# A change to a kernel

A Trainium2 kernel in Tile. Each change is traced through the code before it is run; then its result is given, and at the end why.

## The inputs

From the reference program:

~~~python
D_MODEL = 1024
BATCH = 1
SEQ = 2048
DEPTH = 1
HEAD_DIM = 128
N_ATTN_HEADS = D_MODEL // HEAD_DIM
D_ATTN = N_ATTN_HEADS * HEAD_DIM
D_LRU = D_MODEL
N_LRU_BLOCKS = 8
LRU_BLOCK = D_LRU // N_LRU_BLOCKS
CONV_WIDTH = 4
LRU_C = 8.0
D_MIX = D_ATTN + D_LRU
D_PLE = 256
Q_BLOCK = 128
RMS_EPS = 1e-6
D_IN = 4 * D_ATTN + N_ATTN_HEADS + 2 * D_LRU
SPLIT_POINTS = [D_ATTN, 2 * D_ATTN, 3 * D_ATTN, 3 * D_ATTN + N_ATTN_HEADS,
                4 * D_ATTN + N_ATTN_HEADS, 4 * D_ATTN + N_ATTN_HEADS + D_LRU]
kernel_name = "hymba_fox_rglru_sandwich_ple"
_drawn_inputs = setup_inputs
def setup_inputs(seed: int = 0) -> dict:
    key = jax.random.key(seed)
    ks = jax.random.split(key, 24)
    f32 = jnp.float32
    nrm = lambda k, shape, s: jax.random.normal(k, shape, f32) * s
    x = jax.random.normal(ks[0], (BATCH, SEQ, D_MODEL), f32)
    p = jax.random.normal(ks[1], (DEPTH, BATCH, SEQ, D_PLE), f32)
    w_in = nrm(ks[2], (DEPTH, D_MODEL, D_IN), D_MODEL ** -0.5)
    b_f = jnp.linspace(1.0, 6.0, N_ATTN_HEADS, dtype=f32)[None, :] + nrm(ks[3], (DEPTH, N_ATTN_HEADS), 0.1)
    pre_gain = 1.0 + nrm(ks[4], (DEPTH, D_MODEL), 0.05)
    post_gain = 1.0 + nrm(ks[5], (DEPTH, D_MODEL), 0.05)
    conv_w = nrm(ks[6], (DEPTH, CONV_WIDTH, D_LRU), CONV_WIDTH ** -0.5)
    conv_b = nrm(ks[7], (DEPTH, D_LRU), 0.01)
    w_rgate = nrm(ks[8], (DEPTH, N_LRU_BLOCKS, LRU_BLOCK, LRU_BLOCK), LRU_BLOCK ** -0.5)
    b_rgate = nrm(ks[9], (DEPTH, D_LRU), 0.01)
    w_igate = nrm(ks[10], (DEPTH, N_LRU_BLOCKS, LRU_BLOCK, LRU_BLOCK), LRU_BLOCK ** -0.5)
    b_igate = nrm(ks[11], (DEPTH, D_LRU), 0.01)
    a_pow = jax.random.uniform(ks[12], (DEPTH, D_LRU), f32, minval=0.9, maxval=0.999)
    a0 = a_pow ** (1.0 / LRU_C)
    lru_lambda = jnp.log(a0) - jnp.log1p(-a0)
    attn_out_gain = 1.0 + nrm(ks[13], (DEPTH, D_ATTN), 0.05)
    lru_out_gain = 1.0 + nrm(ks[14], (DEPTH, D_LRU), 0.05)
    w_out = nrm(ks[15], (DEPTH, D_MIX, D_MODEL), D_MIX ** -0.5)
    w_ple = nrm(ks[16], (DEPTH, D_PLE, D_MODEL), D_PLE ** -0.5)
    ple_gain = 1.0 + nrm(ks[17], (DEPTH, D_MODEL), 0.05)
    w_ple_gate = nrm(ks[18], (DEPTH, D_MODEL, D_MODEL), D_MODEL ** -0.5)
    b_ple_gate = nrm(ks[19], (DEPTH, D_MODEL), 0.01)
    return {"x": x, "p": p, "w_in": w_in, "b_f": b_f, "pre_gain": pre_gain,
            "post_gain": post_gain, "conv_w": conv_w, "conv_b": conv_b,
            "w_rgate": w_rgate, "b_rgate": b_rgate, "w_igate": w_igate, "b_igate": b_igate,
            "lru_lambda": lru_lambda, "attn_out_gain": attn_out_gain, "lru_out_gain": lru_out_gain,
            "w_out": w_out, "w_ple": w_ple, "ple_gain": ple_gain,
            "w_ple_gate": w_ple_gate, "b_ple_gate": b_ple_gate}
def setup_inputs(seed=0):
    import zlib
    import numpy as np
    out = dict(_drawn_inputs(seed))
    spreads = {}
    factors = {'b_rgate': 61.208,
     'b_igate': 43.314,
     'ple_gain': 3.1,
     'b_ple_gate': 21.596,
     'attn_out_gain': 2.972,
     'lru_out_gain': 3.2}
    for name, (base, spread) in spreads.items():
        noise = np.random.default_rng([zlib.crc32(name.encode()), seed]).standard_normal(out[name].shape)
        drawn = base * np.exp(spread * noise) if base else spread * noise
        out[name] = __import__('jax').numpy.asarray(drawn.astype(out[name].dtype))
    for name, factor in factors.items():
        out[name] = (out[name] * factor).astype(out[name].dtype)
    return out
~~~

## The kernel

This version passes the check below. Parts that the changes do not touch are left out, as marked.

~~~python
from contextlib import ExitStack
import concourse.bass as bass
import concourse.tile as tile
from concourse import bass_utils, mybir
from concourse.masks import make_identity
from concourse._compat import with_exitstack
F32 = mybir.dt.float32
F32R = mybir.dt.float32r
AF = mybir.ActivationFunctionType
ALU = mybir.AluOpType
PSUM = bass.MemoryType.PSUM
DRAM = bass.MemoryType.DRAM
P = 128
S = 2048
D = 1024
NH = 8
KD = D // P
TB = S // P
NCH = S // 512
EPS = 1e-6
BIG = 3.0e38
QSCALE = 128.0 ** -0.5
LEAD = 3
AHEAD = 3
PS = 431
THB = 4
NPRE = 5
NL = 4
PRE, CW, CB, BR, BI, LAM, AG, LG, BF = 0, 8, 40, 48, 56, 64, 72, 80, 88
class Ctx:
    pass
def f32(ap):
    return ap.bitcast(F32)
def split(nc, src, hi, lo, eh, el):
    if eh == "act":
        nc.scalar.activation(hi, src, AF.Copy)
    elif eh == "dve":
        nc.vector.tensor_copy(hi, src)
    else:
        nc.gpsimd.tensor_copy(hi, src)
    eng = nc.vector if el == "dve" else nc.gpsimd
    eng.tensor_tensor(out=lo, in0=src, in1=f32(hi), op=ALU.subtract)
def mm3(nc, out, ws, xs, start, stop):
    wh, wl = ws
    xh, xl = xs
    nc.tensor.matmul(out, lhsT=wh, rhs=xh, start=start, stop=False)
    nc.tensor.matmul(out, lhsT=wh, rhs=xl, start=False, stop=False)
    nc.tensor.matmul(out, lhsT=wl, rhs=xh, start=False, stop=stop)
@with_exitstack
def hymba_kernel(ctx: ExitStack, tc: tile.TileContext, x, xT, pT, w_t, w_v3, w_v4, w_o, w_ple, w_pg,
                 w_gates, vecs, rows, mgrp, out):
    nc = tc.nc
    const = ctx.enter_context(tc.tile_pool(name="const", bufs=1))
    dram = ctx.enter_context(tc.tile_pool(name="dram", bufs=1, space=DRAM))
    kT_d = dram.tile([NH, P, S], F32, name="kT_d")
    qT_d = dram.tile([NH, P, S], F32, name="qT_d")
    gT_d = dram.tile([NH, P, S], F32, name="gT_d")
    v_d = dram.tile([NH, P, TB, P], F32, name="v_d")
    ya_d = dram.tile([NH, P, S], F32, name="ya_d")
    yl_d = dram.tile([NH, P, S], F32, name="yl_d")
    e_d = dram.tile([S, D], F32, name="e_d")
    m_d = dram.tile([S, D], F32, name="m_d")
    nb_d = dram.tile([4, NH, S], F32, name="nb_d")
    r_d = dram.tile([NH * 4, 512], F32, name="r_d")
    vec = const.tile([P, 89], F32, name="vec")
    nc.scalar.dma_start(out=vec, in_=vecs)
    ident = const.tile([P, P], F32, name="ident")
    make_identity(nc, ident)
    onesq = const.tile([P, P], F32, name="onesq")
    nc.gpsimd.memset(onesq, 1.0)
    cmask = const.tile([P, P], F32, name="cmask")
# ... lines 72 to 74 left out
    mhalf = const.tile([P, 16], F32, name="mhalf")
    nc.gpsimd.memset(mhalf, -0.5)
    tiny = const.tile([P, 1], F32, name="tiny")
    nc.scalar.activation(tiny, mhalf[:, 0:1], AF.Copy, scale=-(2.0 ** -99))
    two = const.tile([P, 16], F32, name="two")
    nc.gpsimd.memset(two, 2.0)
    sp4 = const.tile([P, NH], F32, name="sp4")
    rstd_a = const.tile([P, TB], F32, name="rstd_a")
    rstd_l = const.tile([P, TB], F32, name="rstd_l")
    def log1p_exp_neg_abs(o, a, pool, n):
        t = pool.tile([P, n], F32, name="l1t", bufs=1)
# ... lines 86 to 88 left out
        y = pool.tile([P, n], F32, name="l1y", bufs=1)
# ... lines 90 to 102 left out
    def rsqrt_small(o, ss, pool, n):
        t = pool.tile([P, n], F32, name=f"rs{n}", bufs=2)
        nc.vector.tensor_scalar(t, ss, 1.0 / D, EPS, ALU.mult, ALU.add)
        nc.gpsimd.tensor_tensor(out=o, in0=t, in1=mhalf[:, :n], op=ALU.pow)
    def channel_sums(o, acc, t0, t1, bank):
        for t in range(t0, t1, 4):
            b = bank()
            for i in range(4):
                nc.tensor.transpose(b[:, i * P:(i + 1) * P], acc[:, (t + i) * P:(t + i + 1) * P], ident)
            nc.vector.tensor_reduce(out=o[:, t:t + 4], in_=b.rearrange("p (a c) -> p a c", a=4),
                                    axis=mybir.AxisListType.X, op=ALU.add)
    def pool_(stack, name, bufs=1, side="left", space=None):
        kw = {"side": side} if space is None else {"side": side, "space": space}
        return stack.enter_context(tc.tile_pool(name=name, bufs=bufs, reuse_waits="tile", **kw))
    p1 = ctx.enter_context(ExitStack())
    ps1 = ctx.enter_context(ExitStack())
    kvA_stack = ctx.enter_context(ExitStack())
    xp = pool_(p1, "xp")
    xh, xl = [], []
    for c in range(NCH):
        xh.append(xp.tile([P, KD, 512], F32R, name=f"xh{c}"))
        xl.append(xp.tile([P, KD, 512], F32R, name=f"xl{c}"))
    rx = xp.tile([P, S], F32, name="rx")
    rs_x = xp.tile([P, TB], F32, name="rs_x")
    ps = pool_(ps1, "ps1", 8, space=PSUM)
    def bank():
        return ps.tile([P, 512], F32, name="bank", bufs=6)
    def sbank():
        return ps.tile([P, 512], F32, name="sbank", bufs=2)
    def load_wv(pool, j):
        n = 264 if j == 3 else 256
        src = w_v4 if j == 3 else w_v3[j]
        wh = pool.tile([P, KD, 264], F32R, name="wvh")
        wl = pool.tile([P, KD, 264], F32R, name="wvl")
        yield wh, wl
        for q in range(4):
            ks = slice(2 * q, 2 * q + 2)
            wf = pva.tile([P, 2, 264], F32, name="wvf", bufs=3)
            nc.sync.dma_start(out=wf[:, :, :n], in_=src[:, ks])
            split(nc, wf[:, :, :n], wh[:, ks, :n], wl[:, ks, :n], "act", "dve")
            yield
    def all_wv(pool, j):
        steps = load_wv(pool, j)
        w = next(steps)
        for _ in steps:
            pass
        return w
    def project_v(w, j, t2s=range(8)):
        n = 264 if j == 3 else 256
        wh, wl = w
        for t2 in t2s:
            vo = pva.tile([P, 2, 256], F32, name="vo", bufs=2)
# ... lines 155 to 167 left out
    with ExitStack() as pv:
        pva = pool_(pv, "pva", side="right")
        pvb = pool_(pv, "pvb", side="right")
        zf = pvb.tile([P, NH, TB], F32, name="zf")
        with ExitStack() as p0:
            blocks = []
            pe = pool_(p0, "pe", 2, side="right")
            for t0, n in ((0, 256), (256, 256), (512, 512), (1024, 512), (1536, 512)):
# ... lines 176 to 183 left out
                if o == 0:
                    xk = [pe.tile([P, 2, 512], F32, name="xf", bufs=4) for _ in range(4)]
# ... lines 186 to 203 left out
                ss = pe.tile([P, 4], F32, name="ss")
                for i in range(nb):
                    xr = pe.tile([P, D], F32, name="xr", bufs=2)
# ... lines 207 to 211 left out
                for i in range(nb):
                    bs = slice(i * P, (i + 1) * P)
                    dg = pe.tile([P, P], F32, name="dg0")
# ... lines 215 to 227 left out
        w1 = all_wv(pva, 1)
        b = sbank()
        nc.tensor.transpose(b[:, :P], zf.rearrange("p h t -> p (h t)"), ident)
        lsn = cw_.tile([P, P], F32, name="lsn")
        za = cw_.tile([P, P], F32, name="za")
        zz = cw_.tile([P, P], F32, name="zz")
# ... lines 234 to 237 left out
        w2 = all_wv(pvb, 2)
# ... lines 239 to 244 left out
        mg = cw_.tile([P, 4, P], F32, name="mg")
        nc.sync.dma_start(out=mg, in_=mgrp.rearrange("g k m -> k g m"))
        for g in range(4):
            b = sbank()
            nc.tensor.matmul(b[:, 0:1], lhsT=mg[:, g], rhs=cw[:, P - 1:P], start=True, stop=True)
            off = cw_.tile([P, 1], F32, name="off", bufs=2)
            nc.vector.tensor_copy(off, b[:, 0:1])
            nb = cw_.tile([P, P], F32, name="nb", bufs=2)
            nc.vector.tensor_scalar(nb, cw, off, -1.0, ALU.add, ALU.mult)
            nc.sync.dma_start(out=nb_d[g].rearrange("h (t c) -> (h t) c", c=P), in_=nb)
        lam = cw_.tile([P, NH], F32, name="lam")
        lmx = cw_.tile([P, NH], F32, name="lmx")
        nc.vector.tensor_copy(lam, vec[:, LAM:LAM + NH])
        nc.vector.tensor_scalar(lmx, lam, -1.0, 0.0, ALU.mult, ALU.max)
        for _ in log1p_exp_neg_abs(sp4, lam, cw_, NH):
# ... lines 260 to 264 left out
    HF = 512
    NHF = S // HF
    def load_w(i):
        wh = wp.tile([P, KD, P], F32R, name="wh")
        wl = wp.tile([P, KD, P], F32R, name="wl")
        for q in range(2):
            ks = slice(4 * q, 4 * q + 4)
            wf = wp.tile([P, 4, P], F32, name="wf")
            nc.sync.dma_start(out=wf, in_=w_t[i, :, ks])
            split(nc, wf, wh[:, ks], wl[:, ks], "act", "pool" if i > 4 else "dve")
        return wh, wl
    def project(w, c):
        b = bank()
        for k in range(KD):
            mm3(nc, b, (w[0][:, k], w[1][:, k]), (xh[c][:, k], xl[c][:, k]), k == 0, k == KD - 1)
        return b
    def spill(hb, which, c, b):
        st = sp.tile([P, 512], F32, name="st")
# ... lines 283 to 293 left out
    with ExitStack() as pl_:
        lw = pool_(pl_, "lw", side="right")
        accl = lw.tile([P, S], F32, name="accl")
        for hb in range(NH):
            wgf = lw.tile([P, 2, P], F32, name="wgf", bufs=1)
            nc.sync.dma_start(out=wgf, in_=w_gates[:, hb])
            wgh = lw.tile([P, 2, P], F32R, name="wgh", bufs=1)
            wgl = lw.tile([P, 2, P], F32R, name="wgl", bufs=1)
            split(nc, wgf, wgh, wgl, "act", "pool")
            w = load_w(hb * 5)
            halo = lw.tile([P, 3], F32, name="halo")
            XCs, Gs = [], []
            for hf in range(NHF):
                X = lw.tile([P, 3 + HF], F32, name="X")
# ... lines 308 to 311 left out
                XC = lw.tile([P, HF], F32, name="XC", bufs=NHF)
# ... lines 313 to 328 left out
            for hf in range(NHF):
                G = lw.tile([P, HF], F32, name="G", bufs=NHF)
# ... lines 331 to 339 left out
            for hf in range(NHF):
                XC, G = XCs[hf], Gs[hf]
                R = lw.tile([P, HF], F32, name="R")
                I = lw.tile([P, HF], F32, name="I")
                Dn = lw.tile([P, HF], F32, name="Dn")
                for cc in range(HF // 512):
                    cs = slice(cc * 512, (cc + 1) * 512)
                    XH = lw.tile([P, 512], F32R, name="XH")
                    XL = lw.tile([P, 512], F32R, name="XL")
                    split(nc, XC[:, cs], XH, XL, "act", "pool")
                    spill(hb, 2, hf * (HF // 512) + cc, project(w, hf * (HF // 512) + cc))
                    for gi, (dst, bias) in enumerate(((R, BR), (I, BI))):
                        b = bank()
                        mm3(nc, b, (wgh[:, gi], wgl[:, gi]), (XH, XL), True, True)
                        nc.scalar.activation(dst[:, cs], b, AF.Sigmoid, bias=vec[:, bias + hb:bias + hb + 1])
                nc.scalar.activation(R, R, AF.Tanh, scale=sp4[:, hb:hb + 1])
                nc.vector.tensor_scalar(Dn, R, 1.0, None, ALU.add)
                nc.vector.reciprocal(Dn, Dn)
                Q = lw.tile([P, 3 + HF], F32, name="X")[:, :HF]
                nc.scalar.activation(Q, R, AF.Sqrt, scale=4.0, bias=tiny)
                nc.gpsimd.tensor_tensor(out=I, in0=I, in1=XC, op=ALU.mult)
                nc.vector.tensor_tensor(out=Q, in0=Q, in1=Dn, op=ALU.mult)
                nc.vector.tensor_tensor(out=I, in0=I, in1=Q, op=ALU.mult)
                nc.vector.tensor_scalar(Dn, Dn, 2.0, -1.0, ALU.mult, ALU.add)
                nc.vector.tensor_tensor_scan(R, Dn, I, 0.0 if hf == 0 else carry, ALU.mult, ALU.add)
                if hf < NHF - 1:
                    carry = lw.tile([P, 1], F32, name="carry")
                    nc.vector.tensor_copy(carry, R[:, HF - 1:HF])
                nc.vector.scalar_tensor_tensor(out=G, in0=R, scalar=vec[:, LG + hb:LG + hb + 1], in1=G,
                                               op0=ALU.mult, op1=ALU.mult)
                hs = slice(hf * HF, (hf + 1) * HF)
                nc.sync.dma_start(out=yl_d[hb, :, hs], in_=G)
                if hb == 0:
                    nc.gpsimd.tensor_tensor(out=accl[:, hs], in0=R, in1=R, op=ALU.mult)
                else:
                    nc.gpsimd.tensor_tensor(out=R, in0=R, in1=R, op=ALU.mult)
                    nc.gpsimd.tensor_tensor(out=accl[:, hs], in0=accl[:, hs], in1=R, op=ALU.add)
            if hb == NH - 1:
                sl = lw.tile([P, TB], F32, name="sl", bufs=1)
                channel_sums(sl, accl, 0, TB, sbank)
                rsqrt_small(rstd_l, sl, lw, TB)
            if hb > 0:
                for which in (3, 4):
                    w = load_w((hb - 1) * 5 + which)
                    for c in range(NCH):
                        spill(hb - 1, which, c, project(w, c))
    kvA = pool_(kvA_stack, "kvA", side="right")
    heads = {}
    def load_part(h, n):
        if n == 0:
            s = Ctx()
            kv = kvB if h % 2 else kvA
            s.kh = kv.tile([P, S], F32R, name="kh")
            s.kl = kv.tile([P, S], F32R, name="kl")
            s.vh = kv.tile([P, TB, P], F32R, name="vh")
            s.vl = kv.tile([P, TB, P], F32R, name="vl")
            heads[h] = s
        s = heads[h]
        c = n // 2
        f = ap.tile([P, 4, P], F32, name="kvf", bufs=2) if h else wp.tile([P, 4, P], F32, name="wf")
        if n % 2 == 0:
            cs = slice(c * 512, (c + 1) * 512)
            f = f.rearrange("p a b -> p (a b)")
            nc.sync.dma_start(out=f, in_=kT_d[h, :, cs])
            split(nc, f, s.kh[:, cs], s.kl[:, cs], "act", "pool" if h else "dve")
        else:
            bs = slice(c * 4, c * 4 + 4)
            nc.sync.dma_start(out=f, in_=v_d[h, :, bs])
            split(nc, f, s.vh[:, bs], s.vl[:, bs], "act", "pool" if h else "dve")
    def split_q(h, g, pool=None):
        if pool is None:
            qf = ap.tile([P, 4, P], F32, name="kvf", bufs=2).rearrange("p a b -> p (a b)")
            qh = ap.tile([P, 512], F32R, name="qh", bufs=2)
            ql = ap.tile([P, 512], F32R, name="ql", bufs=2)
        else:
            qf = wp.tile([P, 4, P], F32, name="wf").rearrange("p a b -> p (a b)")
            qh = pool.tile([P, 512], F32R, name=f"qh{g}", bufs=1)
            ql = pool.tile([P, 512], F32R, name=f"ql{g}", bufs=1)
        nc.sync.dma_start(out=qf, in_=qT_d[h, :, g * 512:(g + 1) * 512])
        split(nc, qf, qh, ql, "act", "dve")
        return qh, ql
    early_q = {}
    def load_q(h, g):
        first = h == 0 and g == 0
        u = Ctx()
        u.W = (g + 1) * 512
        u.LW = 1536 if g % 2 == 0 else S
        u.qh, u.ql = early_q.pop(g) if h == 0 and g in early_q else split_q(h, g)
        if g > 0:
            u.bias = (pA if g % 2 == 0 else ap).tile([P, u.LW - 512], F32, name="bias", bufs=1)
            nc.sync.dma_start(out=u.bias[:, :512 * g], in_=nb_d[g, h:h + 1, :512 * g].broadcast_to([P, 512 * g]))
        u.dg = []
        for i in range(4):
            L = 512 * g + (i + 1) * P
            n = (i + 1) * P + (P if i == 0 and g > 0 else 0)
            if first:
                dg = kvA.tile([P, n], F32, name=f"dg{i}", bufs=1)
            else:
                dg = ap.tile([P, max(n, 2 * P)], F32, name=f"dg{i}", bufs=2)[:, :n]
            nc.sync.dma_start(out=dg, in_=nb_d[g, h:h + 1, L - n:L].broadcast_to([P, n]))
            nc.gpsimd.tensor_tensor(out=dg[:, n - P:n], in0=dg[:, n - P:n], in1=cmask, op=ALU.add)
            u.dg.append((L - n, dg))
        return u
    last_w = [load_w((NH - 1) * 5 + which) for which in (3, 4)]
    for which, w in zip((3, 4), last_w):
        for c in range(NCH):
            spill(NH - 1, which, c, project(w, c))
        if which == 3:
            for n in range(8):
                load_part(0, n)
            for g in range(2):
                early_q[g] = split_q(0, g, kvA)
            u0 = load_q(0, 0)
    p1.close()
    ps1.close()
    def load_wk(pool, stage, k, src, tag, engs, eh="act"):
        hi = pool.tile([P, D], F32R, name=f"{tag}h{k}", bufs=1)
        lo = pool.tile([P, D], F32R, name=f"{tag}l{k}", bufs=1)
        for j in range(2):
            js = slice(j * 512, (j + 1) * 512)
            wf = stage[j % len(stage)].tile([P, 512], F32, name="kvf", bufs=2)
            nc.sync.dma_start(out=wf, in_=src[:, k, js])
            split(nc, wf, hi[:, js], lo[:, js], eh, engs[(2 * k + j) % len(engs)])
        return hi, lo
    wL = {}
    w1_stack = ctx.enter_context(ExitStack())
    pA_stack = ctx.enter_context(ExitStack())
    ps3_stack = ctx.enter_context(ExitStack())
    p2 = ctx.enter_context(ExitStack())
    pA = pool_(pA_stack, "pA")
    kvB = pool_(p2, "kvB")
    av = pool_(p2, "av", 2)
    pb = pool_(p2, "pb", 2)
    ap_stack = p2.enter_context(ExitStack())
    ap = pool_(ap_stack, "ap", 2)
    p2s = p2.enter_context(ExitStack())
    psT = pool_(p2s, "psT", PS // 10 % 10, space=PSUM)
    psO = pool_(p2s, "psO", PS % 10, space=PSUM)
    psS_stack = p2s.enter_context(ExitStack())
    psS = pool_(psS_stack, "psS", PS // 100, side="right", space=PSUM)
    acca = av.tile([P, S], F32, name="acca", bufs=1)
    def scores(h, g, u):
        s = heads[h]
        u.P = []
        r4 = av.tile([P, 4], F32, name="r4")
        for i in range(4):
            qb = 4 * g + i
            L = (qb + 1) * P
            pr = (pA if g % 2 == 0 else pb).tile([P, u.LW], F32, name="pr", bufs=4)
            last, dg = u.dg[i]
            cuts = list(range(0, last, 512)) + [last, L]
            m = None
            for a, z in zip(cuts[:-1], cuts[1:]):
                b = psS.tile([P, 512], F32, name="sbank")
                mm3(nc, b[:, :z - a], (u.qh[:, i * P:(i + 1) * P], u.ql[:, i * P:(i + 1) * P]),
                    (s.kh[:, a:z], s.kl[:, a:z]), True, True)
                m2 = av.tile([P, 1], F32, name="m", bufs=8)
                nc.vector.tensor_tensor_reduce(out=pr[:, a:z], in0=b[:, :z - a],
                                               in1=dg if z == L else u.bias[:, a:z],
                                               scale=-1.0, scalar=BIG if m is None else m,
                                               op0=ALU.add, op1=ALU.min, accum_out=m2)
                m = m2
                if z < L:
                    yield
            nc.scalar.activation(pr[:, :L], pr[:, :L], AF.Exp, bias=m, scale=-1.0, accum_out=r4[:, i:i + 1])
            u.P.append(pr)
            yield
        nc.vector.reciprocal(r4, r4)
        rr = h * 4 + g
        nc.sync.dma_start(out=r_d[rr].rearrange("(q p) -> p q", p=P), in_=r4)
        u.rb = av.tile([P, 512], F32, name="rb")
        nc.sync.dma_start(out=u.rb, in_=r_d[rr:rr + 1, :].broadcast_to([P, 512]))
        u.gs = av.tile([P, 512], F32, name="gs")
        nc.sync.dma_start(out=u.gs, in_=gT_d[h, :, g * 512:(g + 1) * 512])
    def values(h, g, u):
        s = heads[h]
        o = psO.tile([P, 512], F32, name="obank")
        nsb = 4 * g + 4
        parts = {}
        for st in range(nsb + AHEAD):
            if st < nsb:
                sb = st
                q0 = max(0, sb - 4 * g)
                b = psT.tile([P, 512], F32, name="tbank")
                for i in range(q0, 4):
                    nc.tensor.transpose(b[:, i * P:(i + 1) * P], u.P[i][:, sb * P:(sb + 1) * P], ident)
                th = av.tile([P, 512], F32R, name="th", bufs=THB)
                tl = av.tile([P, 512], F32R, name="tl", bufs=THB)
                n = slice(q0 * P, 512)
                split(nc, b[:, n], th[:, n], tl[:, n], "act", "dve")
                parts[sb] = (th, tl, n)
            sb = st - AHEAD
            if sb >= 0:
                th, tl, n = parts.pop(sb)
                mm3(nc, o[:, n], (s.vh[:, sb], s.vl[:, sb]), (th[:, n], tl[:, n]), sb == 0, sb == nsb - 1)
            yield
        on = av.tile([P, 512], F32, name="on")
        nc.vector.tensor_tensor(out=on, in0=o, in1=u.rb, op=ALU.mult)
        nc.vector.tensor_tensor(out=u.gs, in0=on, in1=u.gs, op=ALU.mult)
        cs = slice(g * 512, (g + 1) * 512)
        nc.sync.dma_start(out=ya_d[h, :, cs], in_=u.gs)
        eng = nc.vector if (h, g) == (NH - 1, 3) else nc.gpsimd
        if h == 0:
            nc.gpsimd.tensor_tensor(out=acca[:, cs], in0=on, in1=on, op=ALU.mult)
        else:
            eng.tensor_tensor(out=on, in0=on, in1=on, op=ALU.mult)
            eng.tensor_tensor(out=acca[:, cs], in0=acca[:, cs], in1=on, op=ALU.add)
    def merge(a, b):
        na, nb_ = a[1], b[1]
        ia = ib = 0
        ga, gb = a[0], b[0]
        while ib < min(LEAD, nb_):
            next(gb, None)
            ib += 1
        while ia < na or ib < nb_:
            if ib >= nb_ or (ia < na and ia * nb_ <= ib * na):
                next(ga, None)
                ia += 1
            else:
                next(gb, None)
                ib += 1
        for g_ in (ga, gb):
            for _ in g_:
                pass
    stages = [(h, g) for h in range(NH) for g in range(4)]
    units = {stages[0]: u0}
    def load_y(src, tb):
        yf = pA.tile([P, NH, P], F32, name="yf", tag="bias", bufs=1)
        nc.sync.dma_start(out=yf, in_=src[:, :, tb * P:(tb + 1) * P].rearrange("h p t -> p h t"))
        yh = pA.tile([P, NH, P], F32R, name="yh", tag="pr", bufs=4)
        yo = pA.tile([P, NH, P], F32R, name="yo", tag="pr", bufs=4)
        split(nc, yf, yh, yo, "act", "pool")
        return yh, yo
    pend = None
    for n, (h, g) in enumerate(stages):
        u = units.pop((h, g))
        early = ExitStack()
        if n < 2:
            early.enter_context(tc.high_priority(400))
        if n + 1 < len(stages):
            units[stages[n + 1]] = load_q(*stages[n + 1])
        if h + 1 < NH:
            for p_ in range(*((0, 0), (0, 2), (2, 5), (5, 8))[g]):
                load_part(h + 1, p_)
        else:
            if g == 0:
                kvA_stack.close()
                w1 = pool_(w1_stack, "w1", side="right")
            for k in range(*((0, 0), (0, 1), (1, 3), (3, NPRE))[g]):
                wL[k] = load_wk(w1, (ap,), k, w_o[1], "W", ("pool",))
        sc = (scores(h, g, u), 4 * (g + 1))
        if pend is None:
            for _ in sc[0]:
                pass
        else:
            merge((values(*pend), 4 * pend[1] + 6), sc)
        pend = (h, g, u)
        early.close()
    ys = {}
    for tb in range(2):
        ys[tb] = load_y(yl_d, tb)
    psS_stack.close()
    ap_stack.close()
    w2 = pool_(w1_stack, "w2", side="right")
    for k in range(NPRE, KD):
        wL[k] = load_wk(w2, (w2,), k, w_o[1], "W", ("dve", "pool"))
    ps3 = pool_(ps3_stack, "ps3", 4, side="right", space=PSUM)
    vals = values(*pend)
    for _ in range(8):
        next(vals)
    sa = av.tile([P, TB], F32, name="sa", bufs=1)
    for _ in vals:
        pass
    banks = {}
    def bank3():
        return ps3.tile([P, 512], F32, name="bank3")
    def recurrent_half(tb, ks):
        if tb not in banks:
            banks[tb] = [bank3(), bank3()]
        yh, yo = ys[tb]
        for k in ks:
            for j in range(2):
                js = slice(j * 512, (j + 1) * 512)
                mm3(nc, banks[tb][j], (yh[:, k], yo[:, k]), (wL[k][0][:, js], wL[k][1][:, js]),
                    k == 0, k == KD - 1)
    def store_m(tb, pool, tag):
        b2 = banks.pop(tb)
        ys.pop(tb)
        for j in range(2):
            mx = pool.tile([P, 512], F32, name="mx", tag=tag, bufs=THB if tag == "th" else 2)
            nc.scalar.activation(mx, b2[j], AF.Copy, scale=rstd_l[:, tb:tb + 1])
            nc.sync.dma_start(out=m_d[tb * P:(tb + 1) * P, j * 512:(j + 1) * 512], in_=mx)
    def next_y(tb):
        ys[tb + 2] = load_y(yl_d, tb + 2) if tb + 2 < TB else load_y(ya_d, tb + 2 - TB)
    for tb in range(NL):
        recurrent_half(tb, range(KD))
        store_m(tb, av, "th")
        next_y(tb)
    channel_sums(sa, acca, 0, TB, lambda: psT.tile([P, 512], F32, name="tbank"))
    rsqrt_small(rstd_a, sa, av, TB)
    p2.close()
    pse = pool_(ctx, "pse", 4, space=PSUM)
    pw = pool_(w1_stack, "pw", side="right")
    wA = {}
    def wpool(k):
        return w1 if k < NPRE else w2
    with ExitStack() as p3:
        te = pool_(p3, "te", 2)
        wG = {}
        wph = te.tile([P, 2, D], F32R, name="wph", bufs=1)
        wpl = te.tile([P, 2, D], F32R, name="wpl", bufs=1)
        pgb = te.tile([P, D], F32, name="pgb", bufs=1)
        nc.sync.dma_start(out=pgb, in_=rows[1:2, :].broadcast_to([P, D]))
        for k in range(2):
            for j in range(2):
                js = slice(j * 512, (j + 1) * 512)
                wf = te.tile([P, 512], F32, name="wst", tag="mx", bufs=2)
                nc.sync.dma_start(out=wf, in_=w_ple[:, k, js])
                split(nc, wf, wph[:, k, js], wpl[:, k, js], "act", "dve")
        def embed(tb):
            ts = slice(tb * P, (tb + 1) * P)
            pf = te.tile([P, 2, P], F32, name="pf")
            nc.sync.dma_start(out=pf, in_=pT[:, :, ts])
            ph = te.tile([P, 2, P], F32R, name="ph")
            pl = te.tile([P, 2, P], F32R, name="pl")
            split(nc, pf, ph, pl, "act", "dve")
            b2 = [pse.tile([P, 512], F32, name="ebank") for _ in range(2)]
            for j in range(2):
                js = slice(j * 512, (j + 1) * 512)
                for k in range(2):
                    mm3(nc, b2[j], (ph[:, k], pl[:, k]), (wph[:, k, js], wpl[:, k, js]), k == 0, k == 1)
            ss = te.tile([P, 2], F32, name="ess")
            eo = te.tile([P, D], F32, name="eo")
            for j in range(2):
                nc.scalar.activation(eo[:, j * 512:(j + 1) * 512], b2[j], AF.Square, accum_out=ss[:, j:j + 1])
            s1 = te.tile([P, 1], F32, name="es1")
            nc.vector.tensor_tensor(out=s1, in0=ss[:, 0:1], in1=ss[:, 1:2], op=ALU.add)
            er = te.tile([P, 1], F32, name="er")
            rsqrt_small(er, s1, te, 1)
            for j in range(2):
                js = slice(j * 512, (j + 1) * 512)
                nc.vector.scalar_tensor_tensor(out=eo[:, js], in0=b2[j], scalar=er, in1=pgb[:, js],
                                               op0=ALU.mult, op1=ALU.mult)
            nc.sync.dma_start(out=e_d[ts, :], in_=eo)
        for tb in range(TB):
            if tb >= NL:
                recurrent_half(tb, range(KD))
                store_m(tb, te, "mx")
                next_y(tb)
            embed(tb)
            if tb % 2 == 1:
                wA[tb // 2] = load_wk(pw, (w2,), tb // 2, w_o[0], "A", ("dve", "pool"))
    with ExitStack() as p4:
        t4 = pool_(p4, "t4", 2)
        def load_m(tb):
            mt = t4.tile([P, D], F32, name="mt", bufs=1)
            nc.sync.dma_start(out=mt, in_=m_d[tb * P:(tb + 1) * P, :])
            return mt
        mt0 = load_m(0)
        pgain = t4.tile([P, D], F32, name="pgain", bufs=1)
        nc.sync.dma_start(out=pgain, in_=rows[0:1, :].broadcast_to([P, D]))
        def mix_half(tb, ya, mt, j):
            js = slice(j * 512, (j + 1) * 512)
            b = bank3()
            for k in range(KD):
                mm3(nc, b, (ya[0][:, k], ya[1][:, k]), (wA[k][0][:, js], wA[k][1][:, js]), k == 0, k == KD - 1)
            nc.vector.scalar_tensor_tensor(out=mt[:, js], in0=b, scalar=rstd_a[:, tb:tb + 1],
                                           in1=mt[:, js], op0=ALU.mult, op1=ALU.add)
        def load_x(tb):
            xt = t4.tile([P, D], F32, name="xt")
            nc.sync.dma_start(out=xt, in_=x[tb * P:(tb + 1) * P, :])
            return xt
        def residual(tb, mt):
            ts = slice(tb * P, (tb + 1) * P)
            xt = load_x(tb) if tb else xt0
            junk = t4.tile([P, D], mybir.dt.bfloat16, name="junk", bufs=1)
            ss = t4.tile([P, 1], F32, name="ss")
            nc.scalar.activation(junk, mt, AF.Square, accum_out=ss)
            rs = t4.tile([P, 1], F32, name="rsm")
# ... lines 719 to 725 left out
        def turn(ht):
            hh = t4.tile([P, KD, P], F32R, name="hh", bufs=1)
            hl = t4.tile([P, KD, P], F32R, name="hl", bufs=1)
            for q in range(2):
                b = bank3()
                for k in range(4):
                    kk = 4 * q + k
                    nc.tensor.transpose(b[:, k * P:(k + 1) * P], ht[:, kk * P:(kk + 1) * P], ident)
                split(nc, b.rearrange("p (k t) -> p k t", t=P), hh[:, 4 * q:4 * q + 4], hl[:, 4 * q:4 * q + 4],
                      "act", "dve")
            return hh, hl
        def gate_block(tb, ht, hs):
            ts = slice(tb * P, (tb + 1) * P)
            et = t4.tile([P, D], F32, name="et", bufs=1)
            nc.sync.dma_start(out=et, in_=e_d[ts, :])
            for a, z in ((0, 512), (512, 1024)) if tb < TB - 1 else ((0, 512), (512, 768), (768, 1024)):
# ... lines 742 to 745 left out
                gt = t4.tile([P, 512], F32, name="gt")[:, :z - a]
# ... lines 747 to 753 left out
        for tb in range(TB):
            mt = load_m(tb) if tb else mt0
            ya = ys.pop(TB + tb)
            if tb == 0:
                xt0 = load_x(0)
                bgate = t4.tile([P, D], F32, name="bgate", bufs=1)
# ... lines 760 to 772 left out
def kernel(**inputs):
# ... lines 774 to 780 left out
    def block(col):
        return wk[:, :, col:col + P]
    cols = []
    for h in range(NH):
        for base in (4104, 5128, 1024, 0, 3080):
# ... lines 786 to 816 left out
    for name, arr in arrays.items():
        feed[f"in_{name}_dram"] = arr
        args.append(nc.dram_tensor(f"in_{name}_dram", arr.shape, mybir.dt.from_np(arr.dtype),
                                   kind="ExternalInput").ap())
    out = nc.dram_tensor("out_0_dram", (S, D), F32, kind="ExternalOutput").ap()
# ... lines 822 to 826 left out
~~~

## The check

Each version is built for the chip and then run in the instruction-level simulator with its race detector on. The run must end, and the outputs must be finite and agree with the reference within bounds. A version can fail by a data race, a semaphore race, a deadlock, NaN or inf, wrong values, a read of memory that it has not written, or a refusal by the build. The simulator fills memory that was never written with NaN and refuses most reads of bytes that still belong to an earlier tile. Tile gives a tile its slot at its first write; tiles of one tag take their slots in the order in which the code first writes them, while other ready work may be reordered; a deadlock over slots is found when the kernel is built.

## Change 1, to the kernel above

~~~diff
--- before.py
+++ after.py
@@ -406,6 +406,62 @@
             bs = slice(c * 4, c * 4 + 4)
             nc.sync.dma_start(out=f, in_=v_d[h, :, bs])
             split(nc, f, s.vh[:, bs], s.vl[:, bs], "act", "pool" if h else "dve")
+    pieces = {}
+    def load_piece(h, n):
+        c = n // 2
+        f = ap.tile([P, 4, P], F32, name="kvf", bufs=2)
+        if n % 2 == 0:
+            nc.sync.dma_start(out=f.rearrange("p a b -> p (a b)"), in_=kT_d[h, :, c * 512:(c + 1) * 512])
+        else:
+            nc.sync.dma_start(out=f, in_=v_d[h, :, c * 4:c * 4 + 4])
+        pieces[h, n] = f
+    def split_piece(h, n):
+        if n == 0:
+            s = Ctx()
+            kv = kvB if h % 2 else kvA
+            s.kh = kv.tile([P, S], F32R, name="kh")
+            s.kl = kv.tile([P, S], F32R, name="kl")
+            s.vh = kv.tile([P, TB, P], F32R, name="vh")
+            s.vl = kv.tile([P, TB, P], F32R, name="vl")
+            heads[h] = s
+        s = heads[h]
+        f = pieces.pop((h, n))
+        c = n // 2
+        if n % 2 == 0:
+            cs = slice(c * 512, (c + 1) * 512)
+            split(nc, f.rearrange("p a b -> p (a b)"), s.kh[:, cs], s.kl[:, cs], "act", "pool")
+        else:
+            bs = slice(c * 4, c * 4 + 4)
+            split(nc, f, s.vh[:, bs], s.vl[:, bs], "act", "pool")
+    def load_u(h, g):
+        u = Ctx()
+        u.W = (g + 1) * 512
+        u.LW = 1536 if g % 2 == 0 else S
+        u.qf = None
+        if h == 0 and g in early_q:
+            u.qh, u.ql = early_q.pop(g)
+        else:
+            u.qf = ap.tile([P, 512], F32, name="qf", bufs=1)
+            nc.sync.dma_start(out=u.qf, in_=qT_d[h, :, g * 512:(g + 1) * 512])
+        if g > 0:
+            u.bias = (pA if g % 2 == 0 else ap).tile([P, u.LW - 512], F32, name="bias", bufs=1)
+            nc.sync.dma_start(out=u.bias[:, :512 * g], in_=nb_d[g, h:h + 1, :512 * g].broadcast_to([P, 512 * g]))
+        u.dg = []
+        for i in range(4):
+            L = 512 * g + (i + 1) * P
+            n = (i + 1) * P + (P if i == 0 and g > 0 else 0)
+            dg = ap.tile([P, max(n, 2 * P)], F32, name=f"dg{i}", bufs=2)[:, :n]
+            nc.sync.dma_start(out=dg, in_=nb_d[g, h:h + 1, L - n:L].broadcast_to([P, n]))
+            u.dg.append((L - n, dg))
+        return u
+    def split_u(u):
+        if u.qf is not None:
+            u.qh = ap.tile([P, 512], F32R, name="qh", bufs=2)
+            u.ql = ap.tile([P, 512], F32R, name="ql", bufs=2)
+            split(nc, u.qf, u.qh, u.ql, "act", "dve")
+        for _, dg in u.dg:
+            n = dg.shape[1]
+            nc.gpsimd.tensor_tensor(out=dg[:, n - P:n], in0=dg[:, n - P:n], in1=cmask, op=ALU.add)
     def split_q(h, g, pool=None):
         if pool is None:
             qf = ap.tile([P, 4, P], F32, name="kvf", bufs=2).rearrange("p a b -> p (a b)")
@@ -461,6 +517,16 @@
             nc.sync.dma_start(out=wf, in_=src[:, k, js])
             split(nc, wf, hi[:, js], lo[:, js], eh, engs[(2 * k + j) % len(engs)])
         return hi, lo
+    wk1 = {}
+    def load_wk1(pool, stage, k, src, j):
+        if j == 0:
+            wL[k] = (pool.tile([P, D], F32R, name=f"Wh{k}", bufs=1), pool.tile([P, D], F32R, name=f"Wl{k}", bufs=1))
+        wf = stage.tile([P, 512], F32, name="kvf", bufs=2)
+        nc.sync.dma_start(out=wf, in_=src[:, k, j * 512:(j + 1) * 512])
+        wk1[k, j] = wf
+    def split_wk1(k, j):
+        js = slice(j * 512, (j + 1) * 512)
+        split(nc, wk1.pop((k, j)), wL[k][0][:, js], wL[k][1][:, js], "act", "pool")
     wL = {}
     w1_stack = ctx.enter_context(ExitStack())
     pA_stack = ctx.enter_context(ExitStack())
@@ -478,91 +544,82 @@
     psS_stack = p2s.enter_context(ExitStack())
     psS = pool_(psS_stack, "psS", PS // 100, side="right", space=PSUM)
     acca = av.tile([P, S], F32, name="acca", bufs=1)
-    def scores(h, g, u):
+    def score_units(h, g, u):
         s = heads[h]
         u.P = []
-        r4 = av.tile([P, 4], F32, name="r4")
+        u.r4 = av.tile([P, 4], F32, name="r4", bufs=4)
+        rows_ = []
+        def piece(i, a, z, pr, L, mm_, first):
+            b = psS.tile([P, 512], F32, name="sbank")
+            mm3(nc, b[:, :z - a], (u.qh[:, i * P:(i + 1) * P], u.ql[:, i * P:(i + 1) * P]),
+                (s.kh[:, a:z], s.kl[:, a:z]), True, True)
+            m2 = av.tile([P, 1], F32, name="m", bufs=8)
+            nc.vector.tensor_tensor_reduce(out=pr[0][:, a:z], in0=b[:, :z - a],
+                                           in1=u.dg[i][1] if z == L else u.bias[:, a:z],
+                                           scale=-1.0, scalar=BIG if first else mm_[0],
+                                           op0=ALU.add, op1=ALU.min, accum_out=m2)
+            mm_[0] = m2
+            if z < L:
+                return None
+            def exponential():
+                nc.scalar.activation(pr[0][:, :L], pr[0][:, :L], AF.Exp, bias=m2, scale=-1.0,
+                                     accum_out=u.r4[:, i:i + 1])
+                u.P.append(pr[0])
+                if i == 3:
+                    nc.vector.reciprocal(u.r4, u.r4)
+            return exponential
         for i in range(4):
-            qb = 4 * g + i
-            L = (qb + 1) * P
-            pr = (pA if g % 2 == 0 else pb).tile([P, u.LW], F32, name="pr", bufs=4)
-            last, dg = u.dg[i]
+            L = (4 * g + i + 1) * P
+            last = u.dg[i][0]
             cuts = list(range(0, last, 512)) + [last, L]
-            m = None
+            pr, mm_ = [], []
+            def unit(a, z, i=i, L=L, pr=pr, mm_=mm_):
+                first = not pr
+                if first:
+                    pr.append((pA if g % 2 == 0 else pb).tile([P, u.LW], F32, name="pr", bufs=4))
+                    mm_.append(None)
+                return piece(i, a, z, pr, L, mm_, first)
             for a, z in zip(cuts[:-1], cuts[1:]):
-                b = psS.tile([P, 512], F32, name="sbank")
-                mm3(nc, b[:, :z - a], (u.qh[:, i * P:(i + 1) * P], u.ql[:, i * P:(i + 1) * P]),
-                    (s.kh[:, a:z], s.kl[:, a:z]), True, True)
-                m2 = av.tile([P, 1], F32, name="m", bufs=8)
-                nc.vector.tensor_tensor_reduce(out=pr[:, a:z], in0=b[:, :z - a],
-                                               in1=dg if z == L else u.bias[:, a:z],
-                                               scale=-1.0, scalar=BIG if m is None else m,
-                                               op0=ALU.add, op1=ALU.min, accum_out=m2)
-                m = m2
-                if z < L:
-                    yield
-            nc.scalar.activation(pr[:, :L], pr[:, :L], AF.Exp, bias=m, scale=-1.0, accum_out=r4[:, i:i + 1])
-            u.P.append(pr)
-            yield
-        nc.vector.reciprocal(r4, r4)
-        rr = h * 4 + g
-        nc.sync.dma_start(out=r_d[rr].rearrange("(q p) -> p q", p=P), in_=r4)
-        u.rb = av.tile([P, 512], F32, name="rb")
-        nc.sync.dma_start(out=u.rb, in_=r_d[rr:rr + 1, :].broadcast_to([P, 512]))
-        u.gs = av.tile([P, 512], F32, name="gs")
-        nc.sync.dma_start(out=u.gs, in_=gT_d[h, :, g * 512:(g + 1) * 512])
-    def values(h, g, u):
+                rows_.append((unit, a, z))
+        return rows_
+    def turn_probs(g, u, sb):
+        q0 = max(0, sb - 4 * g)
+        b = psT.tile([P, 512], F32, name="tbank")
+        for i in range(q0, 4):
+            nc.tensor.transpose(b[:, i * P:(i + 1) * P], u.P[i][:, sb * P:(sb + 1) * P], ident)
+        th = av.tile([P, 512], F32R, name="th", bufs=THB)
+        tl = av.tile([P, 512], F32R, name="tl", bufs=THB)
+        n = slice(q0 * P, 512)
+        split(nc, b[:, n], th[:, n], tl[:, n], "act", "dve")
+        u.parts[sb] = (th, tl, n)
+    def add_values(h, g, u, sb):
         s = heads[h]
-        o = psO.tile([P, 512], F32, name="obank")
         nsb = 4 * g + 4
-        parts = {}
-        for st in range(nsb + AHEAD):
-            if st < nsb:
-                sb = st
-                q0 = max(0, sb - 4 * g)
-                b = psT.tile([P, 512], F32, name="tbank")
-                for i in range(q0, 4):
-                    nc.tensor.transpose(b[:, i * P:(i + 1) * P], u.P[i][:, sb * P:(sb + 1) * P], ident)
-                th = av.tile([P, 512], F32R, name="th", bufs=THB)
-                tl = av.tile([P, 512], F32R, name="tl", bufs=THB)
-                n = slice(q0 * P, 512)
-                split(nc, b[:, n], th[:, n], tl[:, n], "act", "dve")
-                parts[sb] = (th, tl, n)
-            sb = st - AHEAD
-            if sb >= 0:
-                th, tl, n = parts.pop(sb)
-                mm3(nc, o[:, n], (s.vh[:, sb], s.vl[:, sb]), (th[:, n], tl[:, n]), sb == 0, sb == nsb - 1)
-            yield
+        if sb == 0:
+            u.o = psO.tile([P, 512], F32, name="obank")
+        th, tl, n = u.parts.pop(sb)
+        mm3(nc, u.o[:, n], (s.vh[:, sb], s.vl[:, sb]), (th[:, n], tl[:, n]), sb == 0, sb == nsb - 1)
+    def finish_unit(h, g, u):
+        b = psT.tile([P, 512], F32, name="tbank")
+        for i in range(4):
+            nc.tensor.transpose(b[:, i * P:(i + 1) * P], u.r4[:, i:i + 1].broadcast_to([P, P]), ident)
         on = av.tile([P, 512], F32, name="on")
-        nc.vector.tensor_tensor(out=on, in0=o, in1=u.rb, op=ALU.mult)
+        rb = av.tile([P, 512], F32, name="rb")
+        nc.scalar.activation(rb, b, AF.Copy)
+        nc.vector.tensor_tensor(out=on, in0=u.o, in1=rb, op=ALU.mult)
         nc.vector.tensor_tensor(out=u.gs, in0=on, in1=u.gs, op=ALU.mult)
         cs = slice(g * 512, (g + 1) * 512)
-        nc.sync.dma_start(out=ya_d[h, :, cs], in_=u.gs)
         eng = nc.vector if (h, g) == (NH - 1, 3) else nc.gpsimd
         if h == 0:
             nc.gpsimd.tensor_tensor(out=acca[:, cs], in0=on, in1=on, op=ALU.mult)
         else:
             eng.tensor_tensor(out=on, in0=on, in1=on, op=ALU.mult)
             eng.tensor_tensor(out=acca[:, cs], in0=acca[:, cs], in1=on, op=ALU.add)
-    def merge(a, b):
-        na, nb_ = a[1], b[1]
-        ia = ib = 0
-        ga, gb = a[0], b[0]
-        while ib < min(LEAD, nb_):
-            next(gb, None)
-            ib += 1
-        while ia < na or ib < nb_:
-            if ib >= nb_ or (ia < na and ia * nb_ <= ib * na):
-                next(ga, None)
-                ia += 1
-            else:
-                next(gb, None)
-                ib += 1
-        for g_ in (ga, gb):
-            for _ in g_:
-                pass
-    stages = [(h, g) for h in range(NH) for g in range(4)]
-    units = {stages[0]: u0}
+    def load_gate(h, g, u):
+        u.gs = av.tile([P, 512], F32, name="gs")
+        nc.sync.dma_start(out=u.gs, in_=gT_d[h, :, g * 512:(g + 1) * 512])
+    def store_y(h, g, u):
+        nc.sync.dma_start(out=ya_d[h, :, g * 512:(g + 1) * 512], in_=u.gs)
     def load_y(src, tb):
         yf = pA.tile([P, NH, P], F32, name="yf", tag="bias", bufs=1)
         nc.sync.dma_start(out=yf, in_=src[:, :, tb * P:(tb + 1) * P].rearrange("h p t -> p h t"))
@@ -570,46 +627,108 @@
         yo = pA.tile([P, NH, P], F32R, name="yo", tag="pr", bufs=4)
         split(nc, yf, yh, yo, "act", "pool")
         return yh, yo
-    pend = None
+    stages = [(h, g) for h in range(NH) for g in range(4)]
+    NS = len(stages)
+    t0, t = [], 8
+    for h, g in stages:
+        t0.append(t)
+        t += 4 * g + 4
+    t0.append(t)
+    units = {0: u0}
+    before = {}
+    after = {}
+    def at(d, slot, f):
+        d.setdefault(max(slot, 0), []).append(f)
+    s_at = {}
     for n, (h, g) in enumerate(stages):
-        u = units.pop((h, g))
-        early = ExitStack()
-        if n < 2:
-            early.enter_context(tc.high_priority(400))
-        if n + 1 < len(stages):
-            units[stages[n + 1]] = load_q(*stages[n + 1])
-        if h + 1 < NH:
-            for p_ in range(*((0, 0), (0, 2), (2, 5), (5, 8))[g]):
-                load_part(h + 1, p_)
+        cnt = 4 * g + 4
+        if n == 0:
+            begin, span = 0, 4
         else:
-            if g == 0:
-                kvA_stack.close()
-                w1 = pool_(w1_stack, "w1", side="right")
-            for k in range(*((0, 0), (0, 1), (1, 3), (3, NPRE))[g]):
-                wL[k] = load_wk(w1, (ap,), k, w_o[1], "W", ("pool",))
-        sc = (scores(h, g, u), 4 * (g + 1))
-        if pend is None:
-            for _ in sc[0]:
-                pass
-        else:
-            merge((values(*pend), 4 * pend[1] + 6), sc)
-        pend = (h, g, u)
-        early.close()
+            begin, span = t0[n - 1] - LEAD, t0[n] - t0[n - 1]
+        for j in range(cnt):
+            s_at.setdefault(begin + j * span // cnt, []).append((n, j))
+    def begin_unit(n):
+        h, g = stages[n]
+        u = units[n]
+        u.parts = {}
+        u.units = score_units(h, g, u)
+    def do_load(n):
+        units[n] = load_u(*stages[n])
+    def do_split(n):
+        split_u(units[n])
+    for n in range(1, NS):
+        s0 = t0[n - 1] - LEAD
+        lo = max(t0[n - 2] - LEAD, s0 - 8) if n > 1 else 0
+        at(before, lo, lambda n=n: do_load(n))
+        at(after, min(lo + 4, s0 - 1) if n > 1 else 0, lambda n=n: do_split(n))
+    for n, (h, g) in enumerate(stages):
+        at(before, t0[n] + 1, lambda h=h, g=g, n=n: load_gate(h, g, units[n]))
+    for h in range(1, NH):
+        base = t0[4 * (h - 1)] + 6
+        for p_ in range(8):
+            at(before, base + 4 * p_ - 6, lambda h=h, p_=p_: load_piece(h, p_))
+            at(after, base + 4 * p_, lambda h=h, p_=p_: split_piece(h, p_))
+    def open_w1():
+        kvA_stack.close()
+        w1s.append(pool_(w1_stack, "w1", side="right"))
+    w1s = []
+    last0 = t0[4 * (NH - 1)] + AHEAD + 1
+    at(before, last0, open_w1)
+    for k in range(NPRE - 1):
+        for j in range(2):
+            at(before, last0 + 2 * (2 * k + j), lambda k=k, j=j: load_wk1(w1s[0], ap, k, w_o[1], j))
+            at(after, last0 + 2 * (2 * k + j) + 4, lambda k=k, j=j: split_wk1(k, j))
     ys = {}
+    manual = ExitStack()
+    manual.enter_context(tc.manual_schedule())
+    last_t0 = t0[NS - 1]
+    slots = {}
+    for n, (h, g) in enumerate(stages):
+        for sb in range(4 * g + 4):
+            slots[t0[n] + sb] = (n, sb)
+    def run_slot(t, fill=None):
+        for f in before.pop(t, ()):
+            f()
+        post = []
+        for n, j in s_at.pop(t, ()):
+            if j == 0:
+                begin_unit(n)
+            f, a, z = units[n].units[j]
+            e = f(a, z)
+            if e is not None:
+                post.append(e)
+        if t in slots:
+            n, sb = slots[t]
+            turn_probs(stages[n][1], units[n], sb)
+        for e in post:
+            e()
+        if fill is not None:
+            fill()
+        if t - AHEAD in slots:
+            n, sb = slots[t - AHEAD]
+            h, g = stages[n]
+            add_values(h, g, units[n], sb)
+            if sb == 4 * g + 3:
+                finish_unit(h, g, units[n])
+                at(before, t + 2, lambda h=h, g=g, u=units.pop(n): store_y(h, g, u))
+        for f in after.pop(t, ()):
+            f()
+    for t in range(last_t0 + 1):
+        run_slot(t)
+    for t in sorted(before):
+        if t < last_t0 + 1:
+            raise AssertionError
     for tb in range(2):
         ys[tb] = load_y(yl_d, tb)
     psS_stack.close()
     ap_stack.close()
+    w1 = w1s[0]
     w2 = pool_(w1_stack, "w2", side="right")
-    for k in range(NPRE, KD):
-        wL[k] = load_wk(w2, (w2,), k, w_o[1], "W", ("dve", "pool"))
+    for k in range(NPRE - 1, KD):
+        wL[k] = load_wk(w1 if k < NPRE else w2, (w2,), k, w_o[1], "W", ("dve", "pool"))
     ps3 = pool_(ps3_stack, "ps3", 4, side="right", space=PSUM)
-    vals = values(*pend)
-    for _ in range(8):
-        next(vals)
     sa = av.tile([P, TB], F32, name="sa", bufs=1)
-    for _ in vals:
-        pass
     banks = {}
     def bank3():
         return ps3.tile([P, 512], F32, name="bank3")
@@ -631,10 +750,20 @@
             nc.sync.dma_start(out=m_d[tb * P:(tb + 1) * P, j * 512:(j + 1) * 512], in_=mx)
     def next_y(tb):
         ys[tb + 2] = load_y(yl_d, tb + 2) if tb + 2 < TB else load_y(ya_d, tb + 2 - TB)
-    for tb in range(NL):
-        recurrent_half(tb, range(KD))
-        store_m(tb, av, "th")
-        next_y(tb)
+    todo = [(tb, k) for tb in range(NL) for k in range(KD)]
+    def fill():
+        tb, k = todo.pop(0)
+        recurrent_half(tb, (k,))
+        if k == KD - 1:
+            store_m(tb, av, "th")
+            next_y(tb)
+    end = t0[NS] + AHEAD + 3
+    for t in range(last_t0 + 1, end):
+        run_slot(t, fill if t >= last_t0 + 6 and t < t0[NS] + AHEAD else None)
+    assert not before and not after and not s_at
+    manual.close()
+    while todo:
+        fill()
     channel_sums(sa, acca, 0, TB, lambda: psT.tile([P, 512], F32, name="tbank"))
     rsqrt_small(rstd_a, sa, av, TB)
     p2.close()
~~~

### Trace

1. Hunks, in order.
- `load_piece`/`split_piece`: head loads cut in two (`kvf` bufs=2, `kh/kl/vh/vl`).
- `load_u`/`split_u`: new `qf` bufs=1; `bias`, `dg{i}`, `qh/ql`.
- `load_wk1`/`split_wk1`: `Wh{k}/Wl{k}` in w1, staging in `kvf`.
- `score_units`, `turn_probs`, `add_values`, `finish_unit`: generators become units; `r4` bufs=4; the `r_d` round trip becomes transposes into `tbank`.
- `load_gate`, `store_y`, slot tables `t0`, `s_at`, `before`, `after`, under `tc.manual_schedule()`.
- Tail: weights from `NPRE - 1`, and `fill` puts the recurrent half inside the last stage.

2. Slot numbers. `t0` starts at 8 and gains 4, 8, 12, 16 per head: 8, 12, 20, 32, 48, ..., t0[28]=288, 292, 300, t0[31]=312, t0[32]=328. Score counts: g=0 gives one cut per row (4); g=1, i=0 gives [0,384,640] and i=1 gives [0,512,768] (8); g=2, i=0 gives [0,512,896,1152] (12); g=3 gives 16. These equal `cnt = 4 * g + 4`, so every `units[j]` exists.

3. Are probabilities complete before they are turned? Stage 0 scores run in slots 0..3 and turn at 8. Stage 1 scores run in 5..8 and turn at 12. Stage 31 scores run in 297..308 and turn at 312. `u.P.append` runs in row order in `post`. The `mm_` chain starts with BIG only on `first`. Closed.

4. Do `pr` slots suffice (4 per parity)? Stage n begins at t0[n-1]-3 while stage n-2 still turns. Row i of n-2 is last read at t0[n-1]-4+i, since `q0` drops one row per slot. Row i of n starts at t0[n-1]-3+i*(g of stage n-1, plus 1), always later. Stage 2 has rows at 9, 11, 13, 15 against last reads 8, 9, 10, 11. Closed by `for i in range(q0, 4)`.

5. Query, bias and decay tiles. Loads/splits: n=1 at 0/0; n=2 at 5/8; n=3 at 9/13; n=4 at 21/25; n=5 at 37/41; n=6 at 45/48; n=7 at 49/53. `qf` is always split before the next load. `ap` bias: n=1 is read in 5..8 and n=3 loads at 9; n=5 is read in 45..48 and n=7 loads at 49. `dg` has two slots and the n-2 readers have finished. Each split comes before its first score.

6. Head pieces. For h=1, base=14: load at 8+4p, split at 14+4p. Load p+2 at 16+4p follows split p, so two `kvf` suffice. Splits end at 42; stage 4 reads `kh[:, 0:512]` from slot 29, after split 0 at 14. Stage 5 (45..48) follows all splits. Head 2 overwrites kvA at 54; head 0's last value matmul is at slot 50. kvA closes at 292, after head 6's last add at 290.

7. Weights in w1. `last0` is 292. Item m loads at 292+2m in `before` and splits at 296+2m in `after`. Item 2 loads at 296 before item 0's split at 296, with `kvf` bufs=2. Is this a cycle? The load sits on the sync queue and waits for item 0's split on ACT and Pool. Up to that split, ACT and Pool need score matmuls and dg/gate data already requested in earlier slots. The only sync work behind the load in slot 296 is stage 28's `store_y`, which none of them needs. With order kept per engine, no cycle forms. If `manual_schedule` demanded that every slot be free in whole-program order, it would be a build deadlock. The code does not show that rule.

8. Value staging. `th` bufs=4, AHEAD=3: the turn at t reuses the tile added at t-1. `obank` bufs=1: stage n-1 finishes at t0[n]+2 and stage n starts it at t0[n]+3. `gs` loads at t0[n]+1 and is stored at t0[n+1]+4; stage n+2 loads at t0[n+2]+1, at least one slot later. `r4` with four slots covers three live stages.

9. `fill` and tag `th`. Fills run in 318..330; tb=0 reaches k=7 at 325. There, th of 322..325 are all live and `store_m` asks for two `mx` of tag `th`, while `add_values` for 322 is written after `fill`. ACT's first mx waits for PE's add of 322, whose `th` ACT already wrote. The second waits for the add of 323 in slot 326. Before that PE has the turn of 326, whose `tbank` needs the split of 323 (done), and a fill matmul into tb=1's two other banks. PE does not need ACT's blocked work, so it proceeds. th(326) comes later in the tag order. Again a stall, not a cycle, with per-engine order. Four `bank3` tiles hold tb 0 and 1.

10. `finish_unit`. The transpose of `r4[:, i:i+1].broadcast_to([P, P])` gives r4[b] at column b on every partition, which is the old `rb` layout. The reciprocal is issued at i==3, earlier. The bank goes through `rb` in SBUF by ACT, so the multiply has one PSUM input, `u.o`; the Trainium skill's PSUM page allows VectorE only one. `accum_out` columns 0..3 are written before the reciprocal. Transposes share a bank without accumulation, and Tile orders same-bank engine pairs.

11. SBUF, in bytes. pA 24576+4096=28672; kvB 32768; pb 32768; ap 4096+8192+2048+6144+11264=31744; av 8192+4096 (rb)+4096 (gs)+16384 (th, tl)+4096 (on)=36864, plus about 576 small; kvA 32768+8192+5120=46080; const about 2240. The sum is 211712 against about 208 KiB. It fits by about 1,100, with left-out lines 72 to 74 not counted. w1 still ends with five weights (40960), below kvA's size.

12. Tail. After slot 312 the scores, `ap` readers and w1 splits (last at 310) are done, so closing psS and ap is legal. `load_y` takes pA `pr` slots whose stage 30 turns ended at 311. k=4..7 are loaded before fill at 318. `store_y` for stage 31 runs at 332, inside `end`=334, so the assertion on empty tables holds. The remaining 19 fills run in `while todo`.

13. Weighing. Values, initialisation and ordering close. The riskiest accesses are the third `kvf` load at slot 296 and `mx` in tag `th` at 325, each written before its releasing reader. They close if engines advance independently, by `split_wk1` and `add_values` needing nothing queued behind the wait. A builder refusal as deadlock is the main alternative. The forecast is a pass.

Verdict before the run: it passes the check (chance of passing: 64 in 100).

### Result

The version passed the check. It also gave the right result on a Trainium2 chip.

## Why change 1 passed

A near version deadlocked:

~~~text
DeadlockException: Deadlock detected!
Tile gs_9806 (needed by I-9807, InstDMACopy from kernel.py::620) is waiting for a slot of tag 'gs' (without tag= or offset=, a tile's tag is its name) of pool 'av' (bufs=2); all of that tag's slots are held by gs_9378, gs_9675.
Tile tbank_10090 (needed by I-10091, InstMatmult from kernel.py::589) is waiting for a slot of tag 'tbank' (without tag= or offset=, a tile's tag is its name) of pool 'psT' (bufs=3); all of that tag's slots are held by tbank_10019, tbank_10044, tbank_10072.
If the tiles on a line above must be live at the same time, raise bufs= for their tag or give some of them another tag.
[cut]
~~~

From that version to this one:

~~~diff
--- before.py
+++ after.py
@@ -409,4 +409,12 @@
     pieces = {}
     def load_piece(h, n):
+        c = n // 2
+        f = ap.tile([P, 4, P], F32, name="kvf", bufs=2)
+        if n % 2 == 0:
+            nc.sync.dma_start(out=f.rearrange("p a b -> p (a b)"), in_=kT_d[h, :, c * 512:(c + 1) * 512])
+        else:
+            nc.sync.dma_start(out=f, in_=v_d[h, :, c * 4:c * 4 + 4])
+        pieces[h, n] = f
+    def split_piece(h, n):
         if n == 0:
             s = Ctx()
@@ -417,12 +425,4 @@
             s.vl = kv.tile([P, TB, P], F32R, name="vl")
             heads[h] = s
-        c = n // 2
-        f = ap.tile([P, 4, P], F32, name="kvf", bufs=2)
-        if n % 2 == 0:
-            nc.sync.dma_start(out=f.rearrange("p a b -> p (a b)"), in_=kT_d[h, :, c * 512:(c + 1) * 512])
-        else:
-            nc.sync.dma_start(out=f, in_=v_d[h, :, c * 4:c * 4 + 4])
-        pieces[h, n] = f
-    def split_piece(h, n):
         s = heads[h]
         f = pieces.pop((h, n))
@@ -548,5 +548,5 @@
         s = heads[h]
         u.P = []
-        u.r4 = av.tile([P, 4], F32, name="r4", bufs=3)
+        u.r4 = av.tile([P, 4], F32, name="r4", bufs=4)
         rows_ = []
         def piece(i, a, z, pr, L, mm_, first):
@@ -664,5 +664,5 @@
         at(after, min(lo + 4, s0 - 1) if n > 1 else 0, lambda n=n: do_split(n))
     for n, (h, g) in enumerate(stages):
-        at(before, t0[n] - 1, lambda h=h, g=g, n=n: load_gate(h, g, units[n]))
+        at(before, t0[n] + 1, lambda h=h, g=g, n=n: load_gate(h, g, units[n]))
     for h in range(1, NH):
         base = t0[4 * (h - 1)] + 6
~~~

The tightest place is tag `gs`: pool `av` gives it two slots, and both the load and the store that ends a tile's use go out on `nc.sync`. Stage n's `store_y` runs at t0[n+1]+4, since `finish_unit` comes at t0[n+1]+2 and `at(before, t + 2, ...)` adds two. Stage n+2 needs that slot. If stage n+1 has g=0, t0[n+2] is only t0[n+1]+4. With `at(before, t0[n] + 1, ...)` stage n+2 loads at t0[n+1]+5, one slot after the store. For stages 3 and 5 that is store 52, load 53.

The near version used `t0[n] - 1`: load 51, store 52. The third `gs` load then sits on the sync queue ahead of the store that must free its slot, and neither can go. The message says so: a DMA waits for tag `gs`, bufs=2, held by `gs_9378` and `gs_9675`. Which stages those ids belong to is not printed. The `tbank` wait is likely a consequence: a split waits for a load behind the blocked DMA, and the bank copies queued after it leave the three banks held. The two-slot count comes from the code and message; the rule that slots of a tag follow written first writes comes from the check's text.

The other risky waits, `kvf` at 296 and `mx` at 325, are released by work that does not depend on them.

The trace in hindsight. Step 8 decided it: it compares `gs` load and store and finds "at least one slot later", which is exactly the margin the near version lacked. Step 8 is false in "three live stages": at slot 50, stages 3, 4, 5 and 6 all hold an `r4`. Stage 6's first exponential is written at 49 + 2*8//12 = 50, ahead of `finish_unit` for stage 3 in that slot, so four slots are exactly filled. The other recounted slot numbers hold. The result settles the doubt left in step 7 about `manual_schedule`, the waits of step 9, and the narrow fit of step 11, which rested partly on left-out lines. Step 13 ranked `kvf` and `mx` as riskiest and did not list the one-slot `gs` margin.

To carry over. When a change to a fixed hand-written schedule moves loads and stores of a rotating tag onto one queue, compute for the shortest stage whether the load that reuses a slot is written after the store that frees it.
